# A change to a kernel

A Trainium2 kernel in Tile for eight cores. Each change is traced through the code before it is run; then its result is given, and at the end why.

## The inputs

From the reference program:

~~~python
D_MODEL = 1024
BATCH = 1
SEQ = 256
DEPTH = 2
CHUNK = 64
Q_BLOCK = 128
N_A_LAYERS = DEPTH // 2
N_B_LAYERS = DEPTH - N_A_LAYERS
DIFF_HEAD_DIM = 64
DIFF_V_DIM = 2 * DIFF_HEAD_DIM
DIFF_HEADS = D_MODEL // DIFF_V_DIM
DIFF_WIDTH = DIFF_HEADS * DIFF_V_DIM
MLA_NOPE_DIM = 128
MLA_ROPE_DIM = 64
MLA_V_DIM = 128
MLA_HEADS = D_MODEL // MLA_V_DIM
MLA_Q_RANK = 384
MLA_KV_RANK = 256
ROPE_BASE = 10000.0
N_EXPERTS = 32
N_GROUPS = 8
TOP_K = 2
EXPERT_FF = 256
NORM_EPS = 1e-5
DEEPNORM_ALPHA = (2 * DEPTH) ** 0.25
DEEPNORM_BETA = (8 * DEPTH) ** -0.25
kernel_name = 'hybrid_diffattn_mla_moe_deepnorm'
_drawn_inputs = setup_float32
def setup_float32(seed: int = 0) -> dict:
    key = jax.random.key(0)
    ks = jax.random.split(key, 19)
    d = D_MODEL
    def nrm(k, shape, scale):
        return jax.random.normal(k, shape, dtype=jnp.float32) * scale
    return {
        'x': nrm(ks[0], (BATCH, SEQ, d), 1.0),
        'diff_w_qkv': nrm(ks[1], (N_A_LAYERS, d, 3 * DIFF_WIDTH), d ** -0.5),
        'diff_lambda': nrm(ks[2], (N_A_LAYERS, 4, DIFF_HEAD_DIM), 0.1),
        'diff_subln_g': 1.0 + nrm(ks[3], (N_A_LAYERS, DIFF_V_DIM), 0.01),
        'diff_w_o': nrm(ks[4], (N_A_LAYERS, DIFF_WIDTH, d), DEEPNORM_BETA * DIFF_WIDTH ** -0.5),
        'mla_w_kv_a': nrm(ks[5], (d, MLA_KV_RANK + MLA_ROPE_DIM), d ** -0.5),
        'mla_kv_norm_g': 1.0 + nrm(ks[6], (MLA_KV_RANK,), 0.01),
        'mla_w_kv_b': nrm(ks[7], (MLA_KV_RANK, MLA_HEADS * (MLA_NOPE_DIM + MLA_V_DIM)), MLA_KV_RANK ** -0.5),
        'mla_w_q_a': nrm(ks[8], (N_B_LAYERS, d, MLA_Q_RANK), d ** -0.5),
        'mla_q_norm_g': 1.0 + nrm(ks[9], (N_B_LAYERS, MLA_Q_RANK), 0.01),
        'mla_w_q_b': nrm(ks[10], (N_B_LAYERS, MLA_Q_RANK, MLA_HEADS * (MLA_NOPE_DIM + MLA_ROPE_DIM)), MLA_Q_RANK ** -0.5),
        'mla_w_o': nrm(ks[11], (N_B_LAYERS, MLA_HEADS * MLA_V_DIM, d), DEEPNORM_BETA * (MLA_HEADS * MLA_V_DIM) ** -0.5),
        'router_w': nrm(ks[12], (d, N_EXPERTS), d ** -0.5),
        'router_b': nrm(ks[13], (N_EXPERTS,), 0.01),
        'moe_w_gate': nrm(ks[14], (DEPTH, N_EXPERTS, d, EXPERT_FF), d ** -0.5),
        'moe_w_up': nrm(ks[15], (DEPTH, N_EXPERTS, d, EXPERT_FF), d ** -0.5),
        'moe_w_down': nrm(ks[16], (DEPTH, N_EXPERTS, EXPERT_FF, d), DEEPNORM_BETA * EXPERT_FF ** -0.5),
        'ln_g': 1.0 + nrm(ks[17], (DEPTH, 2, d), 0.01),
        'ln_b': nrm(ks[18], (DEPTH, 2, d), 0.01),
    }
def setup_float32(seed=0):
    import zlib
    import numpy as np
    out = dict(_drawn_inputs(seed))
    spreads = {}
    factors = {'diff_subln_g': 8.0, 'mla_kv_norm_g': 8.0, 'mla_q_norm_g': 8.0}
    for name, (base, spread) in spreads.items():
        noise = np.random.default_rng([zlib.crc32(name.encode()), seed]).standard_normal(out[name].shape)
        drawn = base * np.exp(spread * noise) if base else spread * noise
        out[name] = jnp.asarray(drawn.astype(out[name].dtype))
    for name, factor in factors.items():
        out[name] = (out[name] * factor).astype(out[name].dtype)
    return out
def setup_inputs():
    return {k: jnp.asarray(v).astype(jnp.bfloat16) for k, v in setup_float32(0).items()}
~~~

## The kernel

This version passes the check below. Parts that the changes do not touch are left out, as marked.

~~~python
import math
import numpy as np
import ml_dtypes
import concourse.bass as bass
from concourse import mybir
F32 = mybir.dt.float32
BF = mybir.dt.bfloat16
F16 = mybir.dt.float16
U32 = mybir.dt.uint32
ACT = mybir.ActivationFunctionType
ALU = mybir.AluOpType
AX = mybir.AxisListType
EPS = 1e-5
ALPHA = 4.0 ** 0.25
# ... lines 15 to 20 stand in the diff
        "mla_w_kv_b": (None, c),
        "mla_w_q_b": (None, None, c),
        "moe_w_gate": (None, c, None, None),
        "moe_w_up": (None, c, None, None),
        "moe_w_down": (None, c, None, None),
    }
def _bias_table():
    q = np.arange(128)
    out = np.zeros((9, 128, 384), np.float32)
    for h in range(9):
        slope = 2.0 ** (-(h + 1)) if h < 8 else 0.0
        for t in range(2):
            qa = q + 128 * t
            k = np.arange(128 * (t + 1))
            b = -slope * np.abs(qa[:, None] - k[None, :])
            ok = (k[None, :] // 64) <= (qa[:, None] // 64)
            lo = 0 if t == 0 else 128
            out[h, :, lo : lo + len(k)] = np.where(ok, b, -1e30)
    return out.astype(ml_dtypes.bfloat16)
def _rope_np():
    inv = 10000.0 ** (-np.arange(0, 64, 2, dtype=np.float64) / 64)
    ang = np.arange(256, dtype=np.float64)[None, :] * inv[:, None]
    c, s = np.cos(ang), np.sin(ang)
    return np.concatenate([c, c, -s, s], axis=0).astype(np.float32)
def kernel(tc, ins, outs):
    nc = tc.nc
    out = outs[0]
    cs = _rope_np()
    ss = (np.arange(128)[:, None] % 64 == np.arange(128)[None, :] % 64).astype(np.float32)
    const_np = np.concatenate([np.eye(128, dtype=np.float32), ss, cs * np.float32(QSCALE)], axis=1)
    constd = nc.inline_tensor(const_np, name="constd")
    biasd = nc.inline_tensor(_bias_table(), name="biasd")
# ... lines 53 to 55 left out
    with (
        tc.sbuf_pool(name="wts", bufs=1) as wp,
        tc.sbuf_pool(name="act", bufs=1) as ap,
        tc.sbuf_pool(name="work", bufs=1) as kp,
        tc.psum_pool(name="ps", bufs=1) as pp,
    ):
        def psB(shape=(128, 512), dtype=F32):
            return pp.tile(list(shape), dtype, name="psb", tag="B", bufs=4)
        def psA():
            return pp.tile([128, 4, 512], F32, name="psa", tag="A", bufs=1)
        xs = ap.tile([128, 2, 1024], BF, name="xs")
        nc.sync.dma_start(out=xs[:], in_=ins["x"][0].rearrange("(t p) d -> p t d", p=128))
        const = wp.tile([128, 512], F32, name="const")
        nc.scalar.dma_start(out=const[:], in_=constd[:, :])
        wqkv = wp.tile([128, 3, 8, 128], BF, name="wqkv")
# ... lines 71 to 73 left out
        bias0 = wp.tile([128, 384], BF, name="bias0")
        nc.sync.dma_start(out=bias0[:], in_=biasd[bass.ds(pid_sp, 1)].rearrange("o p f -> p (o f)"))
        prow = wp.tile([96, 128], BF, name="prow")
# ... lines 77 to 82 left out
        lamt = wp.tile([128, 2, 2, 64], BF, name="lamt")
# ... lines 84 to 87 left out
        rwb = wp.tile([128, 8, 32], BF, name="rwb")
        nc.scalar.dma_start(out=rwb[:], in_=ins["router_w"].rearrange("(c p) e -> p c e", p=128))
        rb = wp.tile([32, 32], BF, name="rb")
        nc.scalar.dma_start(out=rb[:], in_=ins["router_b"][:].partition_broadcast(32))
        csh = wp.tile([128, 32], F32, name="csh")
        nc.sync.dma_start(out=csh[:], in_=cshd[bass.ds(pid_sp, 1)].rearrange("o p f -> p (o f)"))
        wo = wp.tile([128, 8, 1024], BF, name="wo0", tag="wo")
        nc.sync.dma_start(out=wo[:], in_=ins["diff_w_o"][0].rearrange("(h p) d -> p h d", p=128))
        def load_moe(l):
            wg, wu, wd = [], [], []
            for e in range(4):
                g = wp.tile([128, 8, 256], BF, name=f"wg{l}{e}", tag="wg", bufs=5)
                u = wp.tile([128, 8, 256], BF, name=f"wu{l}{e}", tag="wu", bufs=5)
                d = wp.tile([128, 2, 1024], BF, name=f"wd{l}{e}", tag="wd", bufs=5)
                nc.sync.dma_start(out=g[:], in_=ins["moe_w_gate"][l, e].rearrange("(c p) f -> p c f", p=128))
                nc.sync.dma_start(out=u[:], in_=ins["moe_w_up"][l, e].rearrange("(c p) f -> p c f", p=128))
                nc.sync.dma_start(out=d[:], in_=ins["moe_w_down"][l, e].rearrange("(j p) d -> p j d", p=128))
                wg.append(g)
                wu.append(u)
                wd.append(d)
            return wg, wu, wd
        moe0 = load_moe(0)
        bias1 = wp.tile([128, 384], BF, name="bias1")
        nc.sync.dma_start(out=bias1[:], in_=biasd[8])
        wqa = wp.tile([128, 8, 384], BF, name="wqa")
        nc.sync.dma_start(out=wqa[:], in_=ins["mla_w_q_a"][0].rearrange("(c p) f -> p c f", p=128))
        wkva = wp.tile([128, 8, 320], BF, name="wkva")
        nc.sync.dma_start(out=wkva[:], in_=ins["mla_w_kv_a"].rearrange("(c p) f -> p c f", p=128))
        wqb = wp.tile([128, 3, 192], BF, name="wqb")
        nc.sync.dma_start(out=wqb[:], in_=ins["mla_w_q_b"][0].rearrange("(c p) f -> p c f", p=128))
        wkvb = wp.tile([128, 2, 256], BF, name="wkvb")
        nc.sync.dma_start(out=wkvb[:], in_=ins["mla_w_kv_b"].rearrange("(c p) f -> p c f", p=128))
        wo1 = wp.tile([128, 8, 1024], BF, name="wo1", tag="wo")
        nc.sync.dma_start(out=wo1[:], in_=ins["mla_w_o"][0].rearrange("(h p) d -> p h d", p=128))
        moe1 = load_moe(1)
        idf = const[:, 0:128]
        ssf = const[:, 128:256]
        csq = const[:, 256:512]
        idb = wp.tile([128, 128], BF, name="idb")
# ... lines 127 to 147 stand in the diff
            for cc in range(4):
                for t in range(2):
                    c = half * 4 + cc
                    nc.tensor.transpose(pt[:, cc, t * 128 : (t + 1) * 128], xs[:, t, c * 128 : (c + 1) * 128], idb[:])
            if half == 0:
                nc.vector.tensor_copy(out=xT[:, 0:4], in_=pt[:])
            else:
                nc.scalar.copy(out=xT[:, 4:8], in_=pt[:])
        par = wp.tile([128, 96], F32, name="par")
        ppar = psB((128, 96), BF)
        nc.tensor.transpose(ppar[:], prow[:], idb[0:96, 0:96])
        nc.vector.tensor_copy(out=par[:], in_=ppar[:])
        def ln_gb(l, i):
            o = (l * 2 + i) * 8
            return par[:, o : o + 8], par[:, 32 + o : 32 + o + 8]
        subg = wp.tile([128, 1], F32, name="subg")
        nc.vector.tensor_scalar(out=subg[:], in0=par[:, 64:65], scalar1=1.0 - LAM0, scalar2=None, op0=ALU.mult)
        xa = ap.tile([128, 8, 32], F32, name="xa")
        nc.vector.tensor_scalar(out=xa[:], in0=xT[:, :, bass.ds(pid_v * 32, 32)], scalar1=ALPHA, scalar2=None, op0=ALU.mult)
        lprod = ap.tile([128, 2, 64], F32, name="lprod")
        nc.vector.tensor_tensor(out=lprod[:], in0=lamt[:, :, 0, :], in1=lamt[:, :, 1, :], op=ALU.mult)
        lsum = ap.tile([128, 2], F32, name="lsum")
        nc.vector.tensor_reduce(out=lsum[:], in_=lprod[:], axis=AX.X, op=ALU.add)
        lexp = ap.tile([128, 2], F32, name="lexp")
        nc.scalar.activation(out=lexp[:], in_=lsum[:], func=ACT.Exp)
        neglam = ap.tile([128, 1], F32, name="neglam")
        nc.vector.tensor_scalar(
# ... lines 175 to 182 stand in the diff
            return a.unsqueeze(2).to_broadcast([128, n, 32])
        def layernorm(z, l, i, dst):
            g, b = ln_gb(l, i)
            st = kp.tile([128, 2, 32], F32, name="st")
            nc.vector.tensor_reduce(out=st[:, 0, :], in_=z[:].rearrange("p c t -> p t c"), axis=AX.X, op=ALU.add)
            sq = kp.tile([128, 8, 32], F32, name="lnsq")
            nc.scalar.activation(out=sq[:], in_=z[:], func=ACT.Square)
            nc.vector.tensor_reduce(out=st[:, 1, :], in_=sq[:].rearrange("p c t -> p t c"), axis=AX.X, op=ALU.add)
            pst = psB((128, 64))
            nc.tensor.matmul(pst[:], onesd[:], st[:].rearrange("p a t -> p (a t)"), start=True, stop=True)
            msq = kp.tile([128, 32], F32, name="msq")
            nc.scalar.activation(out=msq[:], in_=pst[:, 0:32], func=ACT.Square)
            var = kp.tile([128, 32], F32, name="var")
# ... lines 196 to 210 stand in the diff
                inc = cc.remote_dma_broadcast_einops(dst, src, remote_sem=recv, **kw)
                cc.wait_inc(recv, inc, acquire=[dst])
        def moe(l, x1, weights):
# ... lines 214 to 347 stand in the diff
                nc.tensor.matmul(
                    fsum[:].rearrange("p c t -> p (c t)"), idh[:], fr[:, r, :], start=(r == 0), stop=(r == 7)
                )
            return fsum
        def residual(dst, x, ps):
            nc.vector.scalar_tensor_tensor(out=dst[:], in0=x[:], scalar=ALPHA, in1=ps[:], op0=ALU.mult, op1=ALU.add)
        qk = psB()
        for j in range(2):
            for c in range(8):
                nc.tensor.matmul(
                    qk[:, j * 256 : (j + 1) * 256], wqkv[:, j, c, :], xT[:, c, :], start=(c == 0), stop=(c == 7)
                )
        qT = ap.tile([128, 256], F32, name="qT")
        kT = ap.tile([128, 256], F32, name="kT")
        nc.scalar.mul(out=qT[:], in_=qk[:, 0:256], mul=0.125)
        nc.vector.tensor_copy(out=kT[:], in_=qk[:, 256:512])
        vp = psB((128, 2, 128))
        for t in range(2):
            for c in range(8):
                nc.tensor.matmul(
                    vp[:, t, :], xT[:, c, t * 128 : (t + 1) * 128], wqkv[:, 2, c, :], start=(c == 0), stop=(c == 7)
                )
        v0 = ap.tile([128, 2, 128], F32, name="v0")
        nc.scalar.copy(out=v0[:], in_=vp[:])
        KR = [(0, 128), (128, 384)]
        S = psA()
        for cp in range(2):
            r = slice(cp * 64, cp * 64 + 64)
            for t, (a, b) in enumerate(KR):
                nc.tensor.matmul(
                    S[:, cp, a:b], qT[r, t * 128 : (t + 1) * 128], kT[r, 0 : b - a], start=True, stop=False
                )
                nc.tensor.matmul(S[:, cp, a:b], idb[:], bias0[:, a:b], start=False, stop=True)
        nm = ap.tile([128, 4], F32, name="nm")
        sm = ap.tile([128, 4], F32, name="sm")
        P = ap.tile([128, 2, 384], F32, name="P")
        am = ap.tile([128, 384], F32, name="am")
        aTp = psB((128, 384))
        for t, (a, b) in enumerate(KR):
            nc.vector.tensor_reduce(out=nm[:, 2 * t : 2 * t + 2], in_=S[:, 0:2, a:b], axis=AX.X, op=ALU.max, negate=True)
            for cp in range(2):
                i = 2 * t + cp
                nc.scalar.activation(
                    out=P[:, cp, a:b], in_=S[:, cp, a:b], func=ACT.Exp, bias=nm[:, i : i + 1], accum_out=sm[:, i : i + 1]
                )
            nc.vector.reciprocal(out=sm[:, 2 * t : 2 * t + 2], in_=sm[:, 2 * t : 2 * t + 2])
            nc.vector.tensor_scalar(
                out=sm[:, 2 * t + 1 : 2 * t + 2], in0=sm[:, 2 * t + 1 : 2 * t + 2], scalar1=neglam[:, 0:1], scalar2=None, op0=ALU.mult
            )
            nc.vector.tensor_scalar(out=am[:, a:b], in0=P[:, 0, a:b], scalar1=sm[:, 2 * t : 2 * t + 1], scalar2=None, op0=ALU.mult)
            nc.vector.scalar_tensor_tensor(
                out=am[:, a:b], in0=P[:, 1, a:b], scalar=sm[:, 2 * t + 1 : 2 * t + 2], in1=am[:, a:b], op0=ALU.mult, op1=ALU.add
# ... lines 400 to 405 stand in the diff
        oT = psB((128, 256))
        nc.tensor.matmul(oT[:], v0[:, 0, :], aT[:, 0:256], start=True, stop=False, skip_group_check=True)
        nc.tensor.matmul(oT[:, 128:256], v0[:, 1, :], aT[:, 256:384], start=False, stop=True, skip_group_check=True)
        osq = ap.tile([128, 256], F32, name="osq")
        nc.scalar.activation(out=osq[:], in_=oT[:], func=ACT.Square, scale=128.0 ** -0.5)
        oms = psB((128, 256))
        nc.tensor.matmul(oms[:], ones1[:], osq[:], start=True, stop=True)
        orstd = ap.tile([128, 256], F32, name="orstd")
        rsqrt(orstd[:], oms[:], epst[:, 0:1])
        on = ap.tile([128, 8, 32], F32, name="on")
        nc.vector.scalar_tensor_tensor(
            out=on[:].rearrange("p s t -> p (s t)"), in0=oT[:], scalar=subg[:, 0:1], in1=orstd[:], op0=ALU.mult, op1=ALU.mult
        )
        osend = ap.tile([128, 8, 2, 32], F16, name="osend")
        nc.vector.tensor_copy(out=osend[:, :, 0, :], in_=on[:])
        nc.vector.tensor_tensor(out=osend[:, :, 1, :], in0=on[:], in1=osend[:, :, 0, :], op=ALU.subtract)
        orecv = ap.tile([128, 8, 64], F16, name="orecv")
        exchange(orecv[:], osend[:].rearrange("p s h t -> p s (h t)"), rearrange="R p S f -> S p R f")
        hps = psB((128, 8, 64))
        for c in range(8):
            for h in range(8):
                nc.tensor.matmul(
                    hps[:, c, :], wo[:, h, c * 128 : (c + 1) * 128], orecv[:, h, :], start=(h == 0), stop=(h == 7)
                )
        z0 = ap.tile([128, 8, 32], F32, name="z0")
        nc.vector.tensor_tensor(out=z0[:], in0=xa[:], in1=hps[:, :, 0:32], op=ALU.add)
        nc.vector.tensor_tensor(out=z0[:], in0=z0[:], in1=hps[:, :, 32:64], op=ALU.add)
        x1 = ap.tile([128, 8, 32], F32, name="x1")
        layernorm(z0, 0, 0, x1)
        f0 = moe(0, x1, moe0)
        z1 = ap.tile([128, 8, 32], F32, name="z1")
# ... lines 437 to 439 left out
        wkr = wp.tile([128, 8, 128], BF, name="wkr")
# ... lines 441 to 443 left out
        wqr = wp.tile([128, 3, 128], BF, name="wqr")
# ... lines 445 to 447 left out
        x2s = ap.tile([128, 8, 2, 32], F16, name="x2s")
        nc.scalar.copy(out=x2s[:, :, 0, :], in_=x2[:])
        nc.vector.tensor_tensor(out=x2s[:, :, 1, :], in0=x2[:], in1=x2s[:, :, 0, :], op=ALU.subtract)
        lat = psB((128, 6, 64))
        stat = [wqa[:, :, i * 128 : (i + 1) * 128] for i in range(3)]
        stat += [wkva[:, :, i * 128 : (i + 1) * 128] for i in range(2)] + [wkr[:]]
        for i in range(6):
            for c in range(8):
                nc.tensor.matmul(
                    lat[:, i, :], stat[i][:, c, :], x2s[:, c].rearrange("p h t -> p (h t)"), start=(c == 0), stop=(c == 7)
                )
        lraw = ap.tile([128, 6, 32], F32, name="lraw")
        nc.scalar.copy(out=lraw[:], in_=lat[:, :, 0:32])
        nc.vector.tensor_tensor(out=lraw[:], in0=lraw[:], in1=lat[:, :, 32:64], op=ALU.add)
        lsq = ap.tile([128, 5, 32], F32, name="lsq")
        nc.scalar.activation(out=lsq[:, 0:3], in_=lraw[:, 0:3], func=ACT.Square, scale=384.0 ** -0.5)
        nc.scalar.activation(out=lsq[:, 3:5], in_=lraw[:, 3:5], func=ACT.Square, scale=256.0 ** -0.5)
        lss = ap.tile([128, 2, 32], F32, name="lss")
        nc.vector.tensor_reduce(out=lss[:, 0], in_=lsq[:, 0:3].rearrange("p c t -> p t c"), axis=AX.X, op=ALU.add)
        nc.vector.tensor_reduce(out=lss[:, 1], in_=lsq[:, 3:5].rearrange("p c t -> p t c"), axis=AX.X, op=ALU.add)
        kcs = ap.tile([128, 32], F32, name="kcs")
        nc.vector.tensor_tensor(out=kcs[:], in0=lraw[:, 5], in1=csh[:], op=ALU.mult)
        lms = psB((128, 96))
        nc.tensor.matmul(lms[:, 0:64], ones1[:], lss[:].rearrange("p a t -> p (a t)"), start=True, stop=True)
        nc.tensor.matmul(lms[:, 64:96], ssf, kcs[:], start=True, stop=True)
        lr = ap.tile([128, 64], F32, name="lr")
        rsqrt(lr[:], lms[:, 0:64], epst[:, 0:1])
        ln = ap.tile([128, 5, 32], F32, name="ln")
        nc.vector.tensor_tensor(out=ln[:], in0=lraw[:, 0:5], in1=bcc(par[:, 65:70], 5), op=ALU.mult)
        nc.vector.tensor_tensor(out=ln[:, 0:3], in0=ln[:, 0:3], in1=bct(lr[:, 0:32], 3), op=ALU.mult)
        nc.vector.tensor_tensor(out=ln[:, 3:5], in0=ln[:, 3:5], in1=bct(lr[:, 32:64], 2), op=ALU.mult)
        ls = ap.tile([128, 384], F16, name="ls")
        ls5 = ls[:, 0:320].rearrange("p (c h t) -> p c h t", c=5, h=2)
# ... lines 481 to 486 stand in the diff
        )
        krD = ap.tile([128, 8, 32], F32, name="krD")
        nc.gpsimd.tensor_copy(out=krD[:], in_=lg[:].rearrange("p r f -> p (r f)").bitcast(F32).rearrange("p (r f) -> p r f", r=8)[:, :, 160:192])
        def lat_in(ch, part):
            o = ch * 64 + part * 32
            return lg[:, :, o : o + 32]
        qp = psB((128, 2, 256))
        for w, j in ((wqb[:, :, 0:128], 0), (wqr[:], 1)):
            n = 0
            for ch in range(3):
                for part in range(2):
                    nc.tensor.matmul(qp[:, j, :], w[:, ch, :], lat_in(ch, part), start=(n == 0), stop=(n == 5))
                    n += 1
        kp1 = psB((128, 256))
        n = 0
        for ch in range(2):
            for part in range(2):
                nc.tensor.matmul(kp1[:], wkvb[:, ch, 0:128], lat_in(3 + ch, part), start=(n == 0), stop=(n == 3))
                n += 1
        ckc = ap.tile([128, 2, 8, 32], F16, name="ckc")
        for ch in range(2):
            nc.gpsimd.tensor_copy(out=ckc[:, ch], in_=lat_in(3 + ch, 0))
        vp1 = psB((128, 2, 128))
        for t in range(2):
            for ch in range(2):
                nc.tensor.matmul(
                    vp1[:, t, :], ckc[:, ch, 4 * t : 4 * t + 4].rearrange("p r t -> p (r t)"), wkvb[:, ch, 128:256], start=(ch == 0), stop=(ch == 1)
                )
        q1 = ap.tile([128, 256], F32, name="q1")
        nc.scalar.mul(out=q1[:], in_=qp[:, 0], mul=QSCALE)
        qr = ap.tile([128, 256], F32, name="qr")
        nc.vector.tensor_tensor(out=qr[:], in0=qp[:, 1], in1=csq, op=ALU.mult)
        k1 = ap.tile([128, 256], F32, name="k1")
        nc.scalar.copy(out=k1[:], in_=kp1[:])
        v1 = ap.tile([128, 2, 128], F16, name="v1")
        nc.vector.tensor_copy(out=v1[:], in_=vp1[:])
        S1 = psB((128, 384))
        krf = krD[:].rearrange("p r t -> p (r t)")
        for t, (a, b) in enumerate(KR):
            q = slice(t * 128, (t + 1) * 128)
            nc.tensor.matmul(S1[:, a:b], q1[:, q], k1[:, 0 : b - a], start=True, stop=False)
            nc.tensor.matmul(S1[:, a:b], qr[:, q], krf[:, 0 : b - a], start=False, stop=False)
            nc.tensor.matmul(S1[:, a:b], idb[:], bias1[:, a:b], start=False, stop=True)
        nm1 = ap.tile([128, 2], F32, name="nm1")
        sm1 = ap.tile([128, 2], F32, name="sm1")
        P1 = ap.tile([128, 384], F32, name="P1")
        p1 = ap.tile([128, 384], F16, name="p1")
        pTp = psB((128, 384), F16)
        for t, (a, b) in enumerate(KR):
            nc.vector.tensor_reduce(out=nm1[:, t : t + 1], in_=S1[:, a:b], axis=AX.X, op=ALU.max, negate=True)
            nc.scalar.activation(
                out=P1[:, a:b], in_=S1[:, a:b], func=ACT.Exp, bias=nm1[:, t : t + 1], accum_out=sm1[:, t : t + 1]
            )
            nc.vector.reciprocal(out=sm1[:, t : t + 1], in_=sm1[:, t : t + 1])
# ... lines 541 to 546 stand in the diff
        oT1 = psB((128, 256))
        nc.tensor.matmul(oT1[:], v1[:, 0, :], pT[:, 0:256], start=True, stop=False, skip_group_check=True)
        nc.tensor.matmul(oT1[:, 128:256], v1[:, 1, :], pT[:, 256:384], start=False, stop=True, skip_group_check=True)
        os1 = ap.tile([128, 8, 32], F16, name="os1")
        nc.vector.tensor_copy(out=os1[:].rearrange("p s t -> p (s t)"), in_=oT1[:])
        or1 = ap.tile([128, 8, 32], F16, name="or1")
        exchange(or1[:], os1[:], rearrange="R p S f -> S p R f")
        hp1 = psB((128, 8, 32))
        for c in range(8):
            for h in range(8):
                nc.tensor.matmul(
                    hp1[:, c, :], wo1[:, h, c * 128 : (c + 1) * 128], or1[:, h, :], start=(h == 0), stop=(h == 7)
                )
        z2 = ap.tile([128, 8, 32], F32, name="z2")
        residual(z2, x2, hp1)
        x3 = ap.tile([128, 8, 32], F32, name="x3")
        layernorm(z2, 1, 0, x3)
        f1 = moe(1, x3, moe1)
        z3 = ap.tile([128, 8, 32], F32, name="z3")
        residual(z3, x3, f1)
        x4 = ap.tile([128, 8, 32], BF, name="x4")
        layernorm(z3, 1, 1, x4)
        op = psB((128, 256), BF)
        for c in range(8):
            g = c // 2
            nc.tensor.transpose(op[32 * g : 32 * g + 32, (c % 2) * 128 : (c % 2) * 128 + 128], x4[:, c, :], idb[:])
        osb = ap.tile([128, 256], BF, name="osb")
        nc.vector.tensor_copy(out=osb[:], in_=op[:])
        og = ap.tile([128, 8, 256], BF, name="og")
        exchange(og[:], osb[:], repeat="R p f -> S p R f")
        for g in range(4):
# ... lines 578 to 582 left out
~~~

## The check

Each version is built for the chip and then run in the instruction-level simulator with its race detector on. The run must end, and the outputs must be finite and agree with the reference within bounds. A version can fail by a data race, a semaphore race, a deadlock, NaN or inf, wrong values, a read of memory that it has not written, or a refusal by the build. The simulator fills memory that was never written with NaN and refuses most reads of bytes that still belong to an earlier tile. Tile gives a tile its slot at its first write; tiles of one tag take their slots in the order in which the code first writes them, while other ready work may be reordered; a deadlock over slots is found when the kernel is built.

## Change 1, to the kernel above

~~~diff
--- before.py
+++ after.py
@@ -15,6 +15,7 @@
 LAM0 = 0.8 - 0.6 * math.exp(0.0)
 QSCALE = 192.0 ** -0.5
 GROUPS = [list(range(8))]
+CAP = 64
 def input_shard_spec():
     c = ("core_a", "core_b", "hbm")
     return {
@@ -127,21 +128,27 @@
         nc.vector.tensor_copy(out=idb[:], in_=idf)
         idh = wp.tile([128, 128], F16, name="idh")
         nc.gpsimd.tensor_copy(out=idh[:], in_=idf)
-        idhalf = wp.tile([32, 32], F32, name="idhalf")
-        nc.vector.tensor_scalar(out=idhalf[:], in0=const[0:32, 0:32], scalar1=1.0, scalar2=None, op0=ALU.mult)
         onesd = wp.tile([128, 128], F32, name="onesd")
         nc.vector.memset(onesd[:], 1.0 / 1024)
         ones1 = wp.tile([128, 128], F32, name="ones1")
         nc.vector.memset(ones1[:], 1.0)
-        onesh = wp.tile([32, 128], F16, name="onesh")
+        onesh = wp.tile([128, 128], F16, name="onesh")
         nc.vector.memset(onesh[:], 1.0)
         epst = wp.tile([128, 1], F32, name="epst")
         nc.vector.memset(epst[:], EPS)
-        nc.scalar.preload_act_table_set("natural_log_exp_and_others")
+        nc.scalar.preload_act_table_set("exp_and_others")
         rw = wp.tile([128, 8, 32], F32, name="rw")
         nc.gpsimd.tensor_copy(out=rw[:], in_=rwb[:])
-        iota = wp.tile([32, 32], F32, name="iota")
-        nc.gpsimd.iota(iota[:], [[1, 32]], base=0, channel_multiplier=0, allow_small_or_imprecise_dtypes=True)
+        iota2 = wp.tile([128, 128], F32, name="iota2")
+        nc.gpsimd.iota(iota2[:], [[0, 2], [1, 64]], base=0, channel_multiplier=0, allow_small_or_imprecise_dtypes=True)
+        tri = wp.tile([128, 128], F16, name="tri")
+        nc.gpsimd.affine_select(
+            out=tri[:], in_=onesh[:], pattern=[[1, 128]], compare_op=ALU.is_gt, fill=0.0, base=0, channel_multiplier=-1
+        )
+        rbh = wp.tile([32, 8, 4], F32, name="rbh")
+        nc.vector.tensor_scalar(
+            out=rbh[:].rearrange("p g e -> p (g e)"), in0=rb[:], scalar1=0.5, scalar2=None, op0=ALU.add
+        )
         xT = ap.tile([128, 8, 256], BF, name="xT")
         for half in range(2):
             pt = psB((128, 4, 256), BF)
@@ -175,8 +182,11 @@
             out=neglam[:], in0=lexp[:, 1:2], scalar1=lexp[:, 0:1], scalar2=-LAM0, op0=ALU.subtract, op1=ALU.add
         )
         def rsqrt(dst, src, bias=0.0):
-            nc.scalar.activation(out=dst, in_=src, func=ACT.Ln, bias=bias)
-            nc.scalar.activation(out=dst, in_=dst, func=ACT.Exp, scale=-0.5)
+            nc.scalar.activation(out=dst, in_=src, func=ACT.Sqrt, bias=bias)
+            nc.vector.reciprocal(out=dst, in_=dst)
+        def table(name):
+            nc.scalar.preload_act_table_set(name)
+        TEXP, TSQRT = "exp_and_others", "sqrt_and_others"
         def bct(a, n=8):
             return a.unsqueeze(1).to_broadcast([128, n, 32])
         def bcc(a, n=8):
@@ -196,15 +206,15 @@
             nc.vector.scalar_tensor_tensor(
                 out=var[:], in0=pst[:, 32:64], scalar=EPS, in1=msq[:], op0=ALU.add, op1=ALU.subtract
             )
+            zc = kp.tile([128, 8, 32], F32, name="zc")
+            nc.vector.tensor_tensor(out=zc[:], in0=z[:], in1=bct(pst[:, 0:32]), op=ALU.subtract)
+            zg = kp.tile([128, 8, 32], F32, name="zg")
+            nc.vector.tensor_tensor(out=zg[:], in0=zc[:], in1=bcc(g), op=ALU.mult)
             rstd = kp.tile([128, 32], F32, name="rstd")
             rsqrt(rstd[:], var[:])
-            zc = kp.tile([128, 8, 32], F32, name="zc")
-            nc.vector.tensor_tensor(out=zc[:], in0=z[:], in1=bct(pst[:, 0:32]), op=ALU.subtract)
-            zn = kp.tile([128, 8, 32], F32, name="zn")
-            nc.vector.tensor_tensor(out=zn[:], in0=zc[:], in1=bct(rstd[:]), op=ALU.mult)
-            zg = kp.tile([128, 8, 32], F32, name="zg")
-            nc.vector.tensor_tensor(out=zg[:], in0=zn[:], in1=bcc(g), op=ALU.mult)
-            nc.vector.tensor_tensor(out=dst[:], in0=zg[:], in1=bcc(b), op=ALU.add)
+            zr = kp.tile([128, 8, 32], F32, name="zr")
+            nc.vector.tensor_tensor(out=zr[:], in0=zg[:], in1=bct(rstd[:]), op=ALU.mult)
+            nc.vector.tensor_tensor(out=dst[:], in0=zr[:], in1=bcc(b), op=ALU.add)
         def exchange(dst, src, **kw):
             with tc.collective(replica_groups=GROUPS, shared_outs=[dst], sems=1) as cc:
                 (recv,) = cc.sems
@@ -214,134 +224,180 @@
             wg, wu, wd = weights
             xh = kp.tile([128, 8, 32], F16, name="xh")
             nc.scalar.copy(out=xh[:], in_=x1[:])
-            xg = kp.tile([128, 8, 8, 32], F16, name="xg", bufs=1)
-            exchange(
-                xg[:].rearrange("p r c t -> p r (c t)"), xh[:].rearrange("p c t -> p (c t)"), repeat="R p f -> S p R f"
-            )
+            table(TEXP)
             lg = psB((32, 32))
             for c in range(8):
                 nc.tensor.matmul(lg[:], x1[:, c, :], rw[:, c, :], start=(c == 0), stop=(c == 7))
-            th = kp.tile([32, 32], F32, name="rth")
-            nc.scalar.activation(out=th[:], in_=lg[:], func=ACT.Exp, scale=-1.0)
-            sig = kp.tile([32, 32], F32, name="sig")
-            nc.vector.tensor_scalar(out=sig[:], in0=th[:], scalar1=1.0, scalar2=None, op0=ALU.add)
-            nc.vector.reciprocal(out=sig[:], in_=sig[:])
+            xtp = psB((32, 1024), F16)
+            for c in range(8):
+                nc.tensor.transpose(xtp[:, c * 128 : (c + 1) * 128], xh[:, c, :], idh[:])
+            xt = kp.tile([32, 1024], F16, name="xt")
+            nc.scalar.copy(out=xt[:, 0:512], in_=xtp[:, 0:512])
+            nc.scalar.copy(out=xt[:, 512:1024], in_=xtp[:, 512:1024])
+            xg = kp.tile([128, 2, 1024], F16, name="xg")
+            rr = kp.tile([128, 2, 8], F16, name="rr")
+            rs = kp.tile([32, 8, 8], F16, name="rs")
+            th = kp.tile([32, 8, 4], F32, name="rth")
+            nc.scalar.activation(out=th[:].rearrange("p g e -> p (g e)"), in_=lg[:], func=ACT.Tanh, scale=0.5)
+            exchange(xg[:], xt[:], repeat="R (h t) f -> S (R t) h f", sizes={"h": 2})
             sel = kp.tile([32, 8, 4], F32, name="sel")
-            self_ = sel[:].rearrange("p g e -> p (g e)")
-            nc.vector.tensor_tensor(out=self_, in0=sig[:], in1=rb[:], op=ALU.add)
+            nc.vector.scalar_tensor_tensor(out=sel[:], in0=th[:], scalar=0.5, in1=rbh[:], op0=ALU.mult, op1=ALU.add)
             hi = kp.tile([32, 8, 2], F32, name="rhi")
+            pr = kp.tile([32, 8, 2], F32, name="rpr")
             lo = kp.tile([32, 8, 2], F32, name="rlo")
             nc.vector.tensor_tensor(out=hi[:], in0=sel[:, :, 0:2], in1=sel[:, :, 2:4], op=ALU.max)
+            nc.vector.tensor_tensor(out=pr[:], in0=sel[:, :, 0:2], in1=sel[:, :, 2:4], op=ALU.add)
             nc.vector.tensor_tensor(out=lo[:], in0=sel[:, :, 0:2], in1=sel[:, :, 2:4], op=ALU.min)
             t1 = kp.tile([32, 8], F32, name="t1")
-            nc.vector.tensor_tensor(out=t1[:], in0=hi[:, :, 0], in1=hi[:, :, 1], op=ALU.max)
+            nc.vector.tensor_tensor(out=t1[:], in0=hi[:, :, 0], in1=hi[:, :, 1], op=ALU.add)
             t2 = kp.tile([32, 8], F32, name="t2")
-            nc.vector.tensor_tensor(out=t2[:], in0=hi[:, :, 0], in1=hi[:, :, 1], op=ALU.min)
+            nc.vector.tensor_tensor(out=t2[:], in0=pr[:, :, 0], in1=pr[:, :, 1], op=ALU.max)
+            gs = kp.tile([32, 8], F32, name="gs")
+            nc.vector.tensor_tensor(out=gs[:], in0=t1[:], in1=t2[:], op=ALU.max)
+            gm = kp.tile([32, 1], F32, name="gm")
+            nc.vector.tensor_reduce(out=gm[:], in_=gs[:], axis=AX.X, op=ALU.max)
             t3 = kp.tile([32, 8], F32, name="t3")
-            nc.vector.tensor_tensor(out=t3[:], in0=lo[:, :, 0], in1=lo[:, :, 1], op=ALU.max)
-            nc.vector.tensor_tensor(out=t3[:], in0=t3[:], in1=t2[:], op=ALU.max)
-            gs = kp.tile([32, 8], F32, name="gs")
-            nc.vector.tensor_tensor(out=gs[:], in0=t1[:], in1=t3[:], op=ALU.add)
-            g8 = kp.tile([32, 8], F32, name="g8")
-            nc.vector.max(out=g8[:], in_=gs[:])
-            gi = kp.tile([32, 8], U32, name="gi")
-            nc.vector.max_index(out=gi[:], in_max=g8[:], in_values=gs[:])
-            gif = kp.tile([32, 1], F32, name="gif")
-            nc.vector.tensor_copy(out=gif[:], in_=gi[:, 0:1])
-            ngm = kp.tile([32, 8], F32, name="ngm")
+            nc.vector.tensor_tensor(out=t3[:], in0=hi[:, :, 0], in1=hi[:, :, 1], op=ALU.min)
+            t4 = kp.tile([32, 8], F32, name="t4")
+            nc.vector.tensor_tensor(out=t4[:], in0=lo[:, :, 0], in1=lo[:, :, 1], op=ALU.max)
+            sec = kp.tile([32, 8], F32, name="sec")
+            nc.vector.tensor_tensor(out=sec[:], in0=t3[:], in1=t4[:], op=ALU.max)
+            sig = kp.tile([32, 8, 4], F32, name="sig")
+            nc.vector.tensor_scalar(out=sig[:], in0=th[:], scalar1=0.5, scalar2=0.5, op0=ALU.mult, op1=ALU.add)
+            pk = kp.tile([32, 8, 4], F32, name="pk")
+            nc.vector.tensor_tensor(
+                out=pk[:], in0=sel[:], in1=sec[:].unsqueeze(2).to_broadcast([32, 8, 4]), op=ALU.is_ge
+            )
+            ws = kp.tile([32, 8, 4], F32, name="ws")
+            nc.vector.tensor_tensor(out=ws[:], in0=pk[:], in1=sig[:], op=ALU.mult)
+            cu = kp.tile([32, 8, 4], F32, name="cu")
+            ssum = kp.tile([32, 1], F32, name="ssum")
+            nc.vector.scalar_tensor_tensor(
+                out=cu[:],
+                in0=gs[:].unsqueeze(2).to_broadcast([32, 8, 4]),
+                scalar=gm[:, 0:1],
+                in1=ws[:],
+                op0=ALU.is_ge,
+                op1=ALU.mult,
+                accum_out=ssum[:],
+            )
+            nc.vector.tensor_scalar(out=rs[:, :, 4], in0=gs[:], scalar1=gm[:, 0:1], scalar2=None, op0=ALU.is_ge)
+            rinv = kp.tile([32, 1], F32, name="rinv")
+            nc.vector.reciprocal(out=rinv[:], in_=ssum[:])
+            nc.gpsimd.memset(rs[:, :, 5:8], 0.0)
             nc.vector.tensor_scalar(
-                out=ngm[:], in0=iota[:, 0:8], scalar1=gif[:, 0:1], scalar2=-1e30, op0=ALU.not_equal, op1=ALU.mult
-            )
-            ing = kp.tile([32, 32], F32, name="ing")
-            nc.vector.tensor_tensor(
-                out=ing[:].rearrange("p (g e) -> p g e", g=8),
-                in0=sel[:],
-                in1=ngm[:].unsqueeze(2).to_broadcast([32, 8, 4]),
-                op=ALU.add,
-            )
-            e8 = kp.tile([32, 8], F32, name="e8")
-            nc.vector.max(out=e8[:], in_=ing[:])
-            ei = kp.tile([32, 8], U32, name="ei")
-            nc.vector.max_index(out=ei[:], in_max=e8[:], in_values=ing[:])
-            eif = kp.tile([32, 2], F32, name="eif")
-            nc.vector.tensor_copy(out=eif[:], in_=ei[:, 0:2])
-            o1 = kp.tile([32, 32], F32, name="oh1")
-            s1 = kp.tile([32, 2], F32, name="rs12")
-            nc.vector.scalar_tensor_tensor(
-                out=o1[:], in0=iota[:], scalar=eif[:, 0:1], in1=sig[:], op0=ALU.is_equal, op1=ALU.mult, accum_out=s1[:, 0:1]
-            )
-            o2 = kp.tile([32, 32], F32, name="oh2")
-            nc.vector.scalar_tensor_tensor(
-                out=o2[:], in0=iota[:], scalar=eif[:, 1:2], in1=sig[:], op0=ALU.is_equal, op1=ALU.mult, accum_out=s1[:, 1:2]
-            )
-            ssum = kp.tile([32, 1], F32, name="ssum")
-            nc.vector.tensor_tensor(out=ssum[:], in0=s1[:, 0:1], in1=s1[:, 1:2], op=ALU.add)
-            nc.vector.reciprocal(out=ssum[:], in_=ssum[:])
-            cu = kp.tile([32, 32], F32, name="cu")
-            nc.vector.tensor_tensor(out=cu[:], in0=o1[:], in1=o2[:], op=ALU.add)
-            comb = kp.tile([32, 32], F32, name="comb")
-            nc.vector.tensor_scalar(out=comb[:], in0=cu[:], scalar1=ssum[:, 0:1], scalar2=None, op0=ALU.mult)
-            bd = kp.tile([32, 32, 32], F16, name="bd")
-            nc.vector.tensor_tensor(
-                out=bd[:],
-                in0=comb[:].unsqueeze(2).to_broadcast([32, 32, 32]),
-                in1=idhalf[:].unsqueeze(1).to_broadcast([32, 32, 32]),
-                op=ALU.mult,
-            )
-            cbs = kp.tile([128, 8, 128], F16, name="cbs")
-            bdf = bd[:].rearrange("p e t -> p (e t)")
-            for hf in range(2):
-                pc = psB()
-                nc.tensor.matmul(pc[:], onesh[:], bdf[:, hf * 512 : (hf + 1) * 512], start=True, stop=True)
-                dst = cbs[:, hf * 4 : hf * 4 + 4].rearrange("p s f -> p (s f)")
-                if hf == 0:
-                    nc.vector.tensor_copy(out=dst, in_=pc[:])
-                else:
-                    nc.scalar.copy(out=dst, in_=pc[:])
-            cbr = kp.tile([128, 8, 128], F16, name="cbr", bufs=1)
-            exchange(cbr[:], cbs[:], rearrange="R p S f -> S p R f")
-            hs = kp.tile([128, 8, 256], F16, name="hs", bufs=1)
-            for e in range(4):
-                gp, up = psB(), psB()
-                for w, p in ((wg, gp), (wu, up)):
-                    for j in range(2):
-                        for c in range(8):
+                out=rs[:, :, 0:4], in0=cu[:], scalar1=rinv[:, 0:1], scalar2=0.5, op0=ALU.mult, op1=ALU.mult
+            )
+            exchange(rr[:], rs[:], rearrange="R (h t) S f -> S (R t) h f", sizes={"h": 2})
+            pos = psB((128, 4))
+            nc.tensor.matmul(pos[:, 0:2], tri[:], rr[:, :, 4], start=True, stop=False, skip_group_check=True)
+            nc.tensor.matmul(pos[:, 1:2], onesh[:], rr[:, 0, 4:5], start=False, stop=True, skip_group_check=True)
+            nc.tensor.matmul(pos[:, 2:3], onesh[:], rr[:, 0, 4:5], start=True, stop=False, skip_group_check=True)
+            nc.tensor.matmul(pos[:, 2:3], onesh[:], rr[:, 1, 4:5], start=False, stop=True, skip_group_check=True)
+            off = kp.tile([128, 2], F32, name="off")
+            nc.vector.tensor_scalar(out=off[:], in0=rr[:, :, 4], scalar1=-1024.0, scalar2=1024.0, op0=ALU.mult, op1=ALU.add)
+            ps_ = kp.tile([128, 2], F32, name="ps_")
+            nc.vector.tensor_tensor(out=ps_[:], in0=off[:], in1=pos[:, 0:2], op=ALU.add)
+            cnt = kp.tile([1, 1], mybir.dt.int32, name="cnt")
+            nc.vector.tensor_copy(out=cnt[:], in_=pos[0:1, 2:3])
+            fs = kp.tile([128, 8, 8, 32], F16, name="fs")
+            def one_pass(k):
+                pk_ = ps_
+                if k:
+                    pk_ = kp.tile([128, 2], F32, name="pk_")
+                    nc.vector.tensor_scalar(out=pk_[:], in0=ps_[:], scalar1=float(-CAP * k), scalar2=None, op0=ALU.add)
+                pm = kp.tile([128, 2, 128], F16, name="pm")
+                for h in range(2):
+                    nc.vector.tensor_scalar(out=pm[:, h], in0=iota2[:], scalar1=pk_[:, h : h + 1], scalar2=None, op0=ALU.is_equal)
+                xp = psB((128, 8, CAP))
+                for c in range(8):
+                    for h in range(2):
+                        nc.tensor.matmul(
+                            xp[:, c, :], xg[:, h, c * 128 : (c + 1) * 128], pm[:, h, 0:CAP], start=(h == 0), stop=(h == 1)
+                        )
+                xc = kp.tile([128, 8, CAP], F16, name="xc")
+                nc.vector.tensor_copy(out=xc[:, 0:4], in_=xp[:, 0:4])
+                nc.scalar.copy(out=xc[:, 4:8], in_=xp[:, 4:8])
+                wb = psB((128, 4, CAP))
+                for e in range(4):
+                    for h in range(2):
+                        nc.tensor.matmul(
+                            wb[:, e, :],
+                            rr[:, h, e : e + 1].to_broadcast([128, 128]),
+                            pm[:, h, 0:CAP],
+                            start=(h == 0),
+                            stop=(h == 1),
+                        )
+                wbs = kp.tile([128, 4, CAP], F32, name="wbs")
+                nc.scalar.copy(out=wbs[:], in_=wb[:])
+                pmt = psB((128, 2, 128), F16)
+                for h in range(2):
+                    nc.tensor.transpose(pmt[:, h], pm[:, h], idh[:])
+                pt = kp.tile([128, 2, 128], F16, name="pt")
+                nc.scalar.copy(out=pt[:], in_=pmt[:])
+                hs = kp.tile([128, 4, 2, CAP], F16, name="hs")
+                for e in range(4):
+                    gu = psB((128, 2, 2, CAP))
+                    for w, i in ((wg, 0), (wu, 1)):
+                        for j in range(2):
+                            for c in range(8):
+                                nc.tensor.matmul(
+                                    gu[:, i, j], w[e][:, c, j * 128 : (j + 1) * 128], xc[:, c, :], start=(c == 0), stop=(c == 7)
+                                )
+                    tt = kp.tile([128, 2, CAP], F32, name="tt", bufs=2)
+                    nc.scalar.activation(out=tt[:], in_=gu[:, 0], func=ACT.Tanh, scale=0.5)
+                    uw = kp.tile([128, 2, CAP], F32, name="uw", bufs=2)
+                    nc.vector.tensor_tensor(
+                        out=uw[:], in0=wbs[:, e].unsqueeze(1).to_broadcast([128, 2, CAP]), in1=gu[:, 1], op=ALU.mult
+                    )
+                    sl = kp.tile([128, 2, CAP], F32, name="sl", bufs=2)
+                    nc.vector.scalar_tensor_tensor(
+                        out=sl[:], in0=tt[:], scalar=1.0, in1=gu[:, 0], op0=ALU.add, op1=ALU.mult
+                    )
+                    nc.vector.tensor_tensor(out=hs[:, e], in0=sl[:], in1=uw[:], op=ALU.mult)
+                yp = psA()
+                for n in range(2):
+                    for e in range(4):
+                        for j in range(2):
                             nc.tensor.matmul(
-                                p[:, j * 256 : (j + 1) * 256],
-                                w[e][:, c, j * 128 : (j + 1) * 128],
-                                xg[:, :, c, :],
-                                start=(c == 0),
-                                stop=(c == 7),
+                                yp[n * 64 : n * 64 + CAP, n, :],
+                                hs[:, e, j],
+                                wd[e][:, j, n * 512 : (n + 1) * 512],
+                                start=(e == 0 and j == 0),
+                                stop=(e == 3 and j == 1),
                             )
-                tt = kp.tile([128, 512], F32, name="tt", bufs=2)
-                nc.scalar.activation(out=tt[:], in_=gp[:], func=ACT.Exp, scale=-1.0)
-                nc.vector.tensor_scalar(out=tt[:], in0=tt[:], scalar1=1.0, scalar2=None, op0=ALU.add)
-                nc.vector.reciprocal(out=tt[:], in_=tt[:])
-                s = kp.tile([128, 512], F32, name="ssw", bufs=2)
-                nc.vector.tensor_tensor(out=s[:], in0=tt[:], in1=gp[:], op=ALU.mult)
-                s2 = kp.tile([128, 512], F32, name="ssu", bufs=2)
-                nc.vector.tensor_tensor(out=s2[:], in0=s[:], in1=up[:], op=ALU.mult)
-                for j in range(2):
-                    nc.vector.tensor_tensor(
-                        out=hs[:, 2 * e + j].rearrange("p (r t) -> p r t", r=8),
-                        in0=s2[:, j * 256 : (j + 1) * 256].rearrange("p (r t) -> p r t", r=8),
-                        in1=cbr[:, :, e * 32 : (e + 1) * 32],
-                        op=ALU.mult,
+                ys = kp.tile([128, 512], F16, name="ys")
+                nc.vector.tensor_copy(out=ys[0:64], in_=yp[0:64, 0])
+                nc.scalar.copy(out=ys[64:128], in_=yp[64:128, 1])
+                fp = psA()
+                for c in range(8):
+                    n = c // 4
+                    o = fp[:, c % 4, n * 256 : n * 256 + 256]
+                    nc.tensor.matmul(
+                        o,
+                        ys[n * 64 : n * 64 + 64, (c % 4) * 128 : (c % 4) * 128 + 128],
+                        pt[n * 64 : n * 64 + 64].rearrange("p h t -> p (h t)"),
+                        start=True,
+                        stop=True,
                     )
-            fp = psA()
-            fs = kp.tile([128, 8, 8, 32], F16, name="fs", bufs=1)
-            for c in range(8):
-                o = fp[:, c // 2, (c % 2) * 256 : (c % 2) * 256 + 256]
-                for ej in range(8):
-                    nc.tensor.matmul(
-                        o, wd[ej // 2][:, ej % 2, c * 128 : (c + 1) * 128], hs[:, ej, :], start=(ej == 0), stop=(ej == 7)
-                    )
-                src = o.rearrange("p (s t) -> p s t", s=8)
-                if c % 2 == 0:
-                    nc.vector.tensor_copy(out=fs[:, :, c, :], in_=src)
-                else:
-                    nc.scalar.copy(out=fs[:, :, c, :], in_=src)
-            fr = kp.tile([128, 8, 256], F16, name="fr", bufs=1)
+                for c in range(8):
+                    n = c // 4
+                    for h in range(2):
+                        src = fp[:, c % 4, n * 256 + h * 128 : n * 256 + h * 128 + 128].rearrange("p (s t) -> p s t", s=8)
+                        dst = fs[:, :, c, h * 16 : h * 16 + 16]
+                        if k:
+                            nc.vector.tensor_tensor(out=dst, in0=dst, in1=src, op=ALU.add)
+                        elif c % 2 == 0:
+                            nc.vector.tensor_copy(out=dst, in_=src)
+                        else:
+                            nc.scalar.copy(out=dst, in_=src)
+            one_pass(0)
+            nreg = nc.values_load(cnt[0:1, 0:1], min_val=0, max_val=256)
+            with tc.If(nreg > CAP):
+                for k in range(1, 256 // CAP):
+                    one_pass(k)
+            table(TSQRT)
+            fr = kp.tile([128, 8, 256], F16, name="fr")
             exchange(fr[:], fs[:].rearrange("p s c t -> p s (c t)"), rearrange="R p S f -> S p R f")
             fsum = psB((128, 8, 32))
             for r in range(8):
@@ -400,6 +456,7 @@
             )
             for k in range(a, b, 128):
                 nc.tensor.transpose(aTp[:, k : k + 128], am[:, k : k + 128], idf)
+        table(TSQRT)
         aT = ap.tile([128, 384], F32, name="aT")
         nc.scalar.copy(out=aT[:, 0:128], in_=aTp[:, 0:128])
         nc.vector.tensor_copy(out=aT[:, 128:384], in_=aTp[:, 128:384])
@@ -481,6 +538,7 @@
         nc.scalar.copy(out=ls[:].bitcast(F32)[:, 160:192], in_=lms[:, 64:96])
         nc.vector.tensor_copy(out=ls5[:, :, 0, :], in_=ln[:])
         nc.vector.tensor_tensor(out=ls5[:, :, 1, :], in0=ln[:], in1=ls5[:, :, 0, :], op=ALU.subtract)
+        table(TEXP)
         lg = ap.tile([128, 8, 384], F16, name="lg")
         exchange(
             lg[:].rearrange("p r f -> p (r f)").bitcast(U32).rearrange("p (r f) -> p r f", r=8), ls[:].bitcast(U32), repeat="R p f -> S p R f"
@@ -541,6 +599,7 @@
             nc.vector.tensor_scalar(out=p1[:, a:b], in0=P1[:, a:b], scalar1=sm1[:, t : t + 1], scalar2=None, op0=ALU.mult)
             for k in range(a, b, 128):
                 nc.tensor.transpose(pTp[:, k : k + 128], p1[:, k : k + 128], idh[:])
+        table(TSQRT)
         pT = ap.tile([128, 384], F16, name="pT")
         nc.scalar.copy(out=pT[:, 0:128], in_=pTp[:, 0:128])
         nc.vector.tensor_copy(out=pT[:, 128:384], in_=pTp[:, 128:384])
~~~

### Trace

1. The hunks, in order.
 - Constants: adds `CAP = 64`; drops `idhalf` and `iota`; widens `onesh` to [128,128]; adds `iota2`, `tri`, `rbh`.
 - `rsqrt`: becomes Sqrt on ScalarE, then a VectorE reciprocal. `table` is added.
 - `layernorm`: `zc`, `zg`, `zr` are reordered around `rstd`.
 - `moe`, send side: `xt`, `xg`, `rs`, `rr`, with two exchanges that split 32 tokens as (h t).
 - `moe`, router: tanh and max/min arithmetic replace `max_index`.
 - `moe`, compute: `pos`, `cnt`, `one_pass(k)`, a `tc.If`, PSUM tags A (`yp`, `fp`) and B (`xp`, `wb`, `pmt`, `gu`).
 - Three later `table(...)` calls in the attention parts.

2. Constants. `affine_select` keeps 1 where m − p > 0, so `tri[p,m]` is 1 for m > p. `iota2` has pattern 2×64 = 128 values per partition, 0..63 twice, matching the 128 columns. `rbh` is rb + 0.5. The only readers of `idhalf` and the old `iota` are in removed lines. Closed.

3. `rsqrt` computes 1/sqrt(src+bias). In `layernorm`, `var` already carries EPS through `scalar=EPS`. The product (z−mean)·g·rstd+b is unchanged algebraically. `pst` is the only PSUM input of `zc`. Closed.

4. Router. Are the top-two sum and the second value right? With hi0=max(s0,s2), hi1=max(s1,s3), the top-two sum is the maximum of hi0+hi1, s0+s2 and s1+s3, which is `gs`. The second value is max(min(hi0,hi1), max(lo0,lo1)), which is `sec`. `sel` = 0.5·tanh+0.5+rb is sigmoid plus bias. `cu` masks by group, and `ssum` sums the two chosen sigmoids. The 0.5 in `rs[:, :, 0:4]` is the half of silu(g) = 0.5·g·(1+tanh(g/2)), which `sl` leaves out. All eight columns of `rs` are written: 0:4, 4, and 5:8 by memset. Closed.

5. Exchanges. The destination row is R·16+t with h in the free dimension, so a local token is h·16+t. The source partition dimension is split as (h t). The Trainium skill's DMA page warns that a non-leading dimension stepping partitions mis-addresses. How `remote_dma_broadcast_einops` lowers this split is not printed, so it stays an unknown. No exchange lies inside the `If`, so cores that branch differently still issue the same collectives.

6. `pos`. Its first matmul writes columns 0:2 with start; the second adds the h=0 total to column 1, whose bit is set. The third, with start on column 2, clears bits of the bank but not data, and nothing later accumulates on columns 0:2. The fourth adds h=1 to column 2. `ps_` is the rank for selected tokens and at least 1024 for others. With k=3 the others are at least 832, outside 0..63. `cnt` is the count. Closed.

7. `one_pass` sizes.
 - `xp` is 8·64·4 = 2048 B, one bank. `xtp` is 1024·2 = 2048 B.
 - `wb` and `gu` are 1024 B each, and `pmt` is 512 B.
 - Tag B has four banks and tag A four: eight in all. `fp` follows the copies that free `yp`, so tag A does not cycle.
 - Empty slots give x = 0, tanh = 0 and product 0, so no NaN comes from them.
 - SBUF shrinks: `hs` goes from 4096 to 1024 B, and `bd`, `cbs`, `cbr` go away.

8. `yp`. For n=0 the output is partitions 0..63 of bank 0; for n=1 partitions 64..127 of bank 1. K is 128 in both, so these are column tiles and their banks differ. `ys` rows 0..63 hold features 0..511, and rows 64..127 hold 512..1023. Because `iota2` repeats, `pt` rows 64..127 repeat slots 0..63. Values closed.

9. `fp`. The lines are `o = fp[:, c % 4, n * 256 : n * 256 + 256]` with lhsT `ys[n * 64 : n * 64 + 64, ...]` and rhs `pt[n * 64 : n * 64 + 64]`.
 - c=0: rows 0..63, bank 0, columns 0:256.
 - c=3: rows 0..63, bank 3, columns 0:256.
 - c=4: rows 64..127, bank 0, columns 256:512.
 - c=7: rows 64..127, bank 3, columns 256:512.
 So K=64 puts the two halves in disjoint row tiles, and every bank is written by both, over all four quadrants. Does anything order them? All eight are TensorE instructions with no engine between them. No reader separates c=0 from c=4, because the copies start only in the next loop. The Trainium skill's PSUM page says different row tiles may not access one bank at the same time and that software must synchronise them; such writes collide at four or more columns. Here there are 256.

10. Do the matmuls between soften this? c=1, 2 and 3 share c=0's row tile, so c=0 has streamed before c=3 does. The nearest overlap is c=3 on bank 3 with c=4 on bank 0. By the TensorE page, starts and ends are monotone in program order, so an actual time overlap on one bank looks unlikely. A checker judging only by timing could let it through. A checker asking for a semaphore between disjoint row tiles on one bank × quadrant finds none, as queue order alone does not cover row tiles.

11. Do other row-tiled writes behave alike? In the first attention, `S[:, cp, a:b]` with rows `cp * 64` gives each row tile its own bank. The full-height `idb` matmul overlaps both row tiles' rows. That pattern has no pair like c=0 and c=4.

12. Evacuation. Banks 0 and 2 are read by VectorE (c even), banks 1 and 3 by ScalarE (c odd). Each destination is `fs[:, :, c, h*16:...]`, covering 32 tokens. In later passes VectorE adds in place. Values closed.

13. `If` and weights. Layer 1 weights beyond the fifth slot wait for layer 0's readers, which now include those in the `If`. None of those loads is needed inside it, so no cycle shows. Tanh belongs to the exp set and Sqrt is used only after `table(TSQRT)`. The back end also places loads where needed. Closed.

14. Weighing. Arithmetic, token order, space and slots all close. What remains are the unseen lowering of the (h t) split, which cannot be judged, and the `fp` matmuls, where two row tiles write each of four banks with nothing but queue order between them. That pair is present on every schedule and is met in the first pass of layer 0. The forecast is a PSUM bank conflict reported as a race, with real doubt because the intervening matmuls separate the two writes in time.

Verdict before the run: it fails with a data race (chance of passing: 45 in 100).

### Result

The version failed with a data race.

~~~text
concourse.bass_interp.WorkerRaceCondition: Worker process crashed during simulation: 1 (exit code 1), 2 (exit code 1), 3 (exit code 1), 4 (exit code 1), 5 (exit code 1), 6 (exit code 1), 7 (exit code 1), 8 (exit code 1)
Worker 1 raised bass_rust.PsumBankConflict: PSUM bank conflict (core 0): PE WRITE(psa_746) and the earlier PE WRITE(psa_746) both use PSUM bank 4, partitions 0-31, and nothing orders them: the earlier instruction is PE instruction #619 and engine PE is only synchronized with PE instructions through #617. PSUM collision: two Tensor Engine matmuls from different row tiles (stationary operands at SBUF partitions 0 and 64, tiling mode 64x128) write the same PSUM bank quadrant (partitions 0-127 and 0-127) without ordering. The PE array runs different row tiles of one tiling mode concurrently; on tr [cut]
Prior Instruction I-747 :  PE Matmult wait:S[Activation_88]>=26 out=[dt.float32@psa_746_set:[[2048, 128], [1, 256]]] in=[dt.float16@pt_563_set:[[256, 64], [1, 256]], dt.float16@ys_743_set:[[512, 64], [1, 128]]] start_tensor_calc=True stop_tensor_calc=True tile_size=(64, 128) tile_position=(0, 0) ldweights=False  layer=timed_kernel
Current Instruction I-751 :  PE Matmult out=[dt.float32@psa_746_set+256:[[2048, 128], [1, 256]]] in=[dt.float16@pt_563_set+16384:[[256, 64], [1, 256]], dt.float16@ys_743_set+32768:[[512, 64], [1, 128]]] start_tensor_calc=True stop_tensor_calc=True tile_size=(64, 128) tile_position=(64, 0) ldweights=False  layer=timed_kernel
Prior Instruction Traceback:
File "kernel.py", line 492, in kernel
f0 = moe(0, x1, moe0)
File "kernel.py", line 394, in moe
one_pass(0)
File "kernel.py", line 376, in one_pass
nc.tensor.matmul(
~~~

## Trying a fix

Steps 9 and 10 found it: I-747 is c=0, row tile (0, 0); I-751 is c=4, row tile (64, 0), at psa_746 +256, the same bank 4. Indexing banks by `c // 2` gives each row tile two banks of its own; the evacuation must follow.

~~~diff
--- before.py
+++ after.py
@@ -373,5 +373,5 @@
                 for c in range(8):
                     n = c // 4
-                    o = fp[:, c % 4, n * 256 : n * 256 + 256]
+                    o = fp[:, c // 2, (c % 2) * 256 : (c % 2) * 256 + 256]
                     nc.tensor.matmul(
                         o,
@@ -382,7 +382,7 @@
                     )
                 for c in range(8):
-                    n = c // 4
                     for h in range(2):
-                        src = fp[:, c % 4, n * 256 + h * 128 : n * 256 + h * 128 + 128].rearrange("p (s t) -> p s t", s=8)
+                        o = (c % 2) * 256 + h * 128
+                        src = fp[:, c // 2, o : o + 128].rearrange("p (s t) -> p s t", s=8)
                         dst = fs[:, :, c, h * 16 : h * 16 + 16]
                         if k:
~~~

c=0..3 now write banks 0 and 1 of `fp` from rows 0..63, and c=4..7 write banks 2 and 3 from rows 64..127, so no bank sees both row tiles. The eight regions still fill 2048 columns. Each bank now has VectorE and ScalarE readers, which Tile orders, as in the version before the change. Remaining doubt lies in what the abort hid: the `If` arms, layer 1 and the values after the (h t) exchanges. Chance of passing: 77 in 100.

The patched version passed the check.

The run confirms that the build, both layers and the values hold with the new banks; it was not run on a chip, and the output does not show whether a core entered the `If`. The patch cures the fault. In the first pass a bank of `fp` is no longer read by one engine alone: VectorE and ScalarE now take turns on it. "Each bank now has VectorE and ScalarE readers" fails for `if k:`, where `nc.vector.tensor_tensor` reads alone.

## Why change 1 failed

The deciding rule is on the Trainium skill's PSUM page: TensorE writes from different row tiles may not access one bank quadrant at the same time, and software must order them. Between two TensorE writes to one tile, with no other engine's access to it between them, Tile adds only queue order. Before the change the `fp` matmuls contracted over all 128 rows, so no separate row tiles existed.

Three matmuls stand between c and c+4 in the queue, so whether a chip collides is unclear (not run).

The trace in hindsight. The forecast was right, and steps 9 and 10 decided it.

Step 12 is false in "covering 32 tokens": `h * 16 : h * 16 + 16` gives each destination 16 tokens for each of 8 receivers, 128 values per partition. It takes both h to reach 32.

Step 5 rested on an unseen lowering of the (h t) split. The patched version keeps those exchanges and passes, so the doubt is settled for the simulator. Step 10's doubt over a timing-only checker is settled: the detector asks for ordering.

To carry over. When a change contracts over fewer than 128 rows from different start partitions, here 64 rows from 0 and 64, list the PSUM bank and quadrants of every output by row tile. No bank quadrant may be written by two row tiles of one tiling mode with only queue order between them, even at disjoint columns.
